# A change to a kernel

A Trainium2 kernel in Tile for eight cores. Each change is traced through the code before it is run; then its result is given, and at the end why.

## The inputs

From the reference program:

~~~python
D_MODEL = 1024
BATCH = 1
SEQ = 1024
DEPTH = 2
N_META = 16
N_MIXERS = 2
N_A_LAYERS = (DEPTH + 1) // 2
N_B_LAYERS = DEPTH // 2
SC_WIDTH = 3
D_RNN = 1280
RG_BLOCKS = 10
RG_BLOCK_DIM = D_RNN // RG_BLOCKS
RG_CONV_WIDTH = 4
RG_C = 8.0
D_FF = 2816
FFN_CONV_WIDTH = 3
RMS_EPS = 1e-6
kernel_name = "hybrid_shortconv_rglru_convffn"
_first_inputs = setup_float32
_narrow_inputs = setup_float32
~~~

The reference program's inputs, by name, type and shape, before any split over the cores:

~~~text
x: bfloat16 [1, 1024, 1024]
meta_tokens: bfloat16 [16, 1024]
norm_mix_g: bfloat16 [2, 1024]
norm_ffn_g: bfloat16 [2, 1024]
final_norm_g: bfloat16 [1024]
sc_w_in: bfloat16 [1, 1024, 3072]
sc_conv_w: bfloat16 [1, 3, 1024]
sc_w_out: bfloat16 [1, 1024, 1024]
rg_w_in: bfloat16 [1, 1024, 2560]
rg_conv_w: bfloat16 [1, 4, 1280]
rg_conv_b: bfloat16 [1, 1280]
rg_w_gate_a: bfloat16 [1, 10, 128, 128]
rg_b_gate_a: bfloat16 [1, 1280]
rg_w_gate_x: bfloat16 [1, 10, 128, 128]
rg_b_gate_x: bfloat16 [1, 1280]
rg_lambda: bfloat16 [1, 1280]
rg_w_out: bfloat16 [1, 1280, 1024]
ffn_w_up: bfloat16 [2, 1024, 5632]
ffn_conv_w: bfloat16 [2, 3, 5632]
ffn_w_down: bfloat16 [2, 2816, 1024]
~~~

## The kernel

This version passes the check below.

~~~python
import numpy as np
import concourse.bass as bass
from concourse import mybir
from concourse.libnrt import (
    PhysicalAddress,
    get_dma_mask_from_physical,
    logical_to_physical_core_id,
)
from concourse.kernels.custom_comms.operand import DstId, remote_transfer
from concourse.masks import make_identity
BF = mybir.dt.bfloat16
F32 = mybir.dt.float32
I32 = mybir.dt.int32
ACTF = mybir.ActivationFunctionType
OP = mybir.AluOpType
GROUPS = [list(range(8))]
EPS = 1e-6
NT = 272
CH = ((0, 144), (144, 272))
def input_shard_spec():
    return {
        "sc_conv_w": (None, None, "hbm"),
        "sc_w_out": (None, "hbm", None),
        "rg_conv_w": (None, None, "hbm"),
        "rg_conv_b": (None, "hbm"),
        "rg_w_gate_a": (None, "hbm", None, None),
        "rg_b_gate_a": (None, "hbm"),
        "rg_w_gate_x": (None, "hbm", None, None),
        "rg_b_gate_x": (None, "hbm"),
        "rg_lambda": (None, "hbm"),
        "rg_w_out": (None, "hbm", None),
        "ffn_w_down": (None, "hbm", None),
    }
def kernel(tc, ins, outs):
    nc = tc.nc
    x, meta, out = ins["x"], ins["meta_tokens"], outs[0]
    V, S, P, T = nc.vector, nc.scalar, nc.gpsimd, nc.tensor
    pid = nc.sync.partition_id()
    par = nc.sync.snap(pid % 2)
    grp = nc.sync.snap(pid // 2)
    table = np.zeros((8, 20), np.float32)
    for r in range(8):
        for q in range(8):
            table[r, q] = float(q % 2 == r % 2 and q // 2 < r // 2)
        table[r, 8:16] = 1 - table[r, 0:8]
        table[r, 16] = r % 2
        table[r, 17] = 1 - r % 2
        table[r, 18] = r // 2 == 0
        table[r, 19] = r // 2 != 0
    table_d = nc.inline_tensor(table, name="core_table")
    const = tc.sbuf_pool(name="const", bufs=1)
    wpool = tc.sbuf_pool(name="weights", bufs=1)
    apool = tc.sbuf_pool(name="acts", bufs=2)
    tpool = tc.sbuf_pool(name="temps", bufs=3)
    psum = tc.psum_pool(name="psum", bufs=1)
    with const as cp, wpool as wp, apool as ap, tpool as tp, psum as pp:
        def ps_up(name="pu"):
            return pp.tile([128, 512], F32, tag="up", bufs=5, name=name)
        def ps_dn(name="pd"):
            return pp.tile([128, 512], F32, tag="dn", bufs=2, name=name)
        def ps_st(name="pst"):
            return pp.tile([128, 512], F32, tag="st", bufs=1, name=name)
        recent = []
        def wload(dst, src, after=None):
            inst = nc.sync.dma_start(out=dst, in_=src)
            for dep in ([after] if after is not None else []) + recent[-4:-3]:
                tc.add_manual_dep(
                    inst.ins,
                    dep.ins.name,
                    mybir.DependencyInfo(mybir.DependencyClass.Sync, mybir.DependencyReason.DATA),
                    reason="bounded dma queue",
                )
            recent.append(inst)
        rows = 256
        xt = [ap.tile([128, 1024], BF, tag="o", bufs=2, name=f"x{c}") for c in range(2)]
        mt = ap.tile([32, 1024], BF, tag="hbf", bufs=1, name="mt")
        ctab = cp.tile([128, 20], F32, name="ctab")
        mrow = cp.tile([16, 128], BF, name="mrow")
        prow = cp.tile([68, 128], BF, name="prow")
        frow = [cp.tile([66, 256], BF, name=f"frow{l}") for l in range(2)]
        gfin = cp.tile([128, 1024], BF, name="gfin")
        nc.sync.dma_start(out=xt[0][:], in_=x[0, bass.ds(grp * rows, 128), :])
        nc.scalar.dma_start(out=mt[0:16, :], in_=meta[:, :])
        nc.scalar.dma_start(out=mrow[:], in_=ins["norm_mix_g"].rearrange("l (k p) -> (l k) p", p=128))
        nc.sync.dma_start(
            out=ctab[:], in_=table_d[bass.ds(pid, 1), :].broadcast_to([128, 20])
        )
        nc.sync.dma_start(out=mt[16:32, :], in_=x[0, bass.ds((grp + 3) % 4 * rows + 240, 16), :])
        small = [
            (0, ins["norm_ffn_g"].rearrange("l (k p) -> (l k) p", p=128)),
            (16, ins["sc_conv_w"][0].rearrange("t (k p) -> (t k) p", p=128)),
            (28, ins["rg_conv_w"][0].rearrange("t (k p) -> (t k) p", p=128)),
            (48, ins["rg_conv_b"].rearrange("o (k p) -> (o k) p", p=128)),
            (53, ins["rg_b_gate_a"].rearrange("o (k p) -> (o k) p", p=128)),
            (58, ins["rg_b_gate_x"].rearrange("o (k p) -> (o k) p", p=128)),
            (63, ins["rg_lambda"].rearrange("o (k p) -> (o k) p", p=128)),
        ]
        scin_d = ins["sc_w_in"][0].rearrange("(k p) e -> p k e", p=128)
        scin = [wp.tile([128, 8, 3, 256], BF, tag=f"W0_{q}", name=f"scin{q}") for q in range(2)]
        wload(xt[1][:], x[0, bass.ds(grp * rows + 128, 128), :])
        for q in range(2):
            for i in (1, 2, 0):
                for k in range(2):
                    wload(
                        scin[q][:, 4 * k : 4 * k + 4, i, :],
                        scin_d[:, 4 * k : 4 * k + 4, bass.ds(par * 512 + (i * 1024 + q * 256), 256)],
                    )
                if q == 0 and i == 1:
                    for r0, src in small:
                        nc.sync.dma_start(out=prow[r0 : r0 + src.shape[0], :], in_=src)
        for l in range(2):
            nc.sync.dma_start(
                out=frow[l][:],
                in_=ins["ffn_conv_w"][l].flatten().rearrange("(q s) -> q s", s=256),
            )
        scout = wp.tile([128, 4, 1024], BF, tag="S", name="scout")
        scout_d = ins["sc_w_out"][0].rearrange("(k p) e -> p k e", p=128)
        for q in range(4):
            wload(scout[:, q, :], scout_d[:, q, :])
        up_d = [ins["ffn_w_up"][l].rearrange("(k p) e -> p k e", p=128) for l in range(2)]
        dn_d = [ins["ffn_w_down"][l].rearrange("(k p) e -> p k e", p=128) for l in range(2)]
        def load_up(l):
            tiles = []
            for q in range(6):
                w = 256 if q < 5 else 128
                t = wp.tile([128, 8, 2, 256], BF, tag="up", bufs=6, name=f"up{l}_{q}")
                for i in range(2):
                    for k in range(2):
                        wload(
                            t[:, 4 * k : 4 * k + 4, i, :w],
                            up_d[l][:, 4 * k : 4 * k + 4, bass.ds(par * 1408 + (i * 2816 + q * 256), w)],
                        )
                tiles.append(t)
            return tiles
        def load_dn(l, after=None):
            ts = [wp.tile([128, 6, 1024], BF, tag=f"dn_{q}", name=f"dn{l}_{q}") for q in range(2)]
            for f in range(11):
                wload(ts[f // 6][:, f % 6, :], dn_d[l][:, f, :], after if f == 0 else None)
            return ts
        up0 = load_up(0)
        nc.sync.dma_start(
            out=gfin[:], in_=ins["final_norm_g"][:].unsqueeze(0).broadcast_to([128, 1024])
        )
        dn0 = load_dn(0)
        E = mybir.EngineType
        order = tc.manual_schedule(engines={E.PE, E.DVE, E.Activation, E.Pool})
        order.__enter__()
        ident = cp.tile([128, 128], BF, name="ident")
        make_identity(nc, ident[:])
        ones = cp.tile([128, 128], BF, name="ones")
        onec = cp.tile([128, 1], BF, name="onec")
        half = cp.tile([128, 128], BF, name="half")
        V.memset(ones[:], 1.0)
        V.memset(onec[:], 1.0 / 1024.0)
        V.tensor_scalar(out=half[:], in0=ident[:], scalar1=0.5, scalar2=None, op0=OP.mult)
        e0 = cp.tile([32, 16], BF, name="e0")
        recv = [[cp.tile([128, 8, CH[c][1] - CH[c][0]], BF, name=f"recv{s}_{c}") for c in range(2)] for s in range(2)]
        frecv = [[cp.tile([128, w], BF, name=f"frecv{c}{q}") for q, w in enumerate((512, 256, 256))] for c in range(2)]
        ag = cp.tile([128, 8, 10], F32, name="ag")
        for f in frecv[0] + frecv[1]:
            P.memset(f[:], 0.0)
        hT = cp.tile([128, 8, NT], BF, name="hT")
        pr = cp.tile([128, 84], F32, name="pr")
        cf = cp.tile([128, 5], F32, name="cf")
        hb = cp.tile([128, 10], F32, name="hb")
        G_MIX, G_FFN, SCW, RGW, RGB, BA, BX, LAM = 0, 16, 32, 44, 64, 69, 74, 79
        pend = []
        fw = [cp.tile([128, 6, 11], F32, name=f"fwsel{l}") for l in range(2)]
        def col(i):
            return pr[:, i : i + 1]
        def x_chunk(c, nm):
            s, e = CH[c]
            o = 16 if c == 0 else 0
            for kk in range(4):
                ps = ps_up("px")
                v = ps[:].rearrange("p (i n) -> p i n", i=2)
                for i in range(2):
                    ks = slice((2 * kk + i) * 128, (2 * kk + i) * 128 + 128)
                    T.matmul(v[:, i, o : o + 128], xt[c][:, ks], ident[:], start=i == 0, stop=c == 1 and i == 1)
                    if c == 0:
                        T.matmul(v[:, i, 0:16], mt[:, ks], e0[:], start=False, stop=i == 1)
                (S.copy if c else V.tensor_copy)(hT[:, 2 * kk : 2 * kk + 2, s:e], v[:, :, 0 : e - s])
                S.activation(nm.sq[:, 2 * kk : 2 * kk + 2, : e - s], v[:, :, 0 : e - s], ACTF.Square)
        def mix_params():
            ps = ps_st("ppm")
            T.matmul(ps[:, 0:16], mrow[:], ident[:16, :16], start=True, stop=True)
            V.tensor_copy(out=pr[:, 0:16], in_=ps[:, 0:16])
        def params():
            ps = ps_dn("ppr")
            T.matmul(ps[:, 0:68], prow[:], ident[:68, :68], start=True, stop=True)
            V.tensor_copy(out=pr[:, 16:84], in_=ps[:, 0:68])
        def ffn_params(l):
            full = cp.tile([128, 132], F32, name=f"fwfull{l}")
            fv = full[:].rearrange("p (q s) -> p q s", s=2)
            ps = ps_dn("pfw")
            for s in range(2):
                T.matmul(ps[:, 66 * s : 66 * s + 66], frow[l][:, s * 128 : s * 128 + 128], ident[:66, :66], start=s == 0, stop=s == 1)
            V.tensor_copy(out=fv, in_=ps[:, 0:132].rearrange("p (s q) -> p q s", s=2))
            sel = fw[l]
            f4 = full[:].rearrange("p (a b j) -> p a b j", b=2, j=11)
            V.tensor_tensor(out=sel[:], in0=f4[:, :, 1, :], in1=f4[:, :, 0, :], op=OP.subtract)
            V.scalar_tensor_tensor(
                out=sel[:], in0=sel[:], scalar=ctab[:, 16:17], in1=f4[:, :, 0, :], op0=OP.mult, op1=OP.add
            )
        sp = cp.tile([128, 5], F32, name="sp")
        def decay_logs():
            S.activation(sp[:], pr[:, LAM : LAM + 5], ACTF.Abs)
            S.activation(sp[:], sp[:], ACTF.Exp, scale=-1.0)
            S.activation(sp[:], sp[:], ACTF.Ln, bias=1.0)
        def decay_params():
            V.tensor_scalar(out=cf[:], in0=pr[:, LAM : LAM + 5], scalar1=-1.0, scalar2=0.0, op0=OP.mult, op1=OP.max)
            V.tensor_scalar(out=hb[:], in0=pr[:, BA : BA + 10], scalar1=0.5, scalar2=None, op0=OP.mult)
            V.tensor_tensor(out=cf[:], in0=cf[:], in1=sp[:], op=OP.add)
            V.tensor_scalar(out=cf[:], in0=cf[:], scalar1=-4.0, scalar2=None, op0=OP.mult)
        def rsqrt_newton(dst, src, n, eps=EPS):
            xe = tp.tile([128, 2], F32, tag="nx", bufs=2, name="nx")[:, :n]
            t = tp.tile([128, 2], F32, tag="nt", bufs=2, name="nt")[:, :n]
            pend.append(lambda: V.tensor_scalar(out=xe, in0=src, scalar1=eps, scalar2=None, op0=OP.add))
            pend.append(lambda: V.tensor_scalar(
                out=t.bitcast(I32), in0=xe.bitcast(I32), scalar1=1, scalar2=None, op0=OP.logical_shift_right
            ))
            pend.append(lambda: V.tensor_scalar(
                out=dst.bitcast(I32), in0=t.bitcast(I32), scalar1=-1.0, scalar2=float(0x5F3759DF),
                op0=OP.mult, op1=OP.add,
            ))
            for c3 in (3.0, 12.0):
                if n == 1:
                    pend.append(lambda: V.tensor_scalar(out=t, in0=xe, scalar1=dst, scalar2=dst, op0=OP.mult, op1=OP.mult))
                else:
                    pend.append(lambda: V.tensor_tensor(out=t, in0=dst, in1=dst, op=OP.mult))
                    pend.append(lambda: V.tensor_tensor(out=t, in0=t, in1=xe, op=OP.mult))
                pend.append(lambda c3=c3: V.scalar_tensor_tensor(out=dst, in0=t, scalar=-c3, in1=dst, op0=OP.add, op1=OP.mult))
        def step():
            if pend:
                pend.pop(0)()
        def flush():
            while pend:
                step()
        halo = [None]
        spare = cp.tile([128, 1], F32, name="spare")
        epst = cp.tile([128, 1], F32, name="epst")
        V.memset(epst[:], EPS)
        class Norm:
            def __init__(self, c, hal, gcol):
                self.c, self.hal, self.gcol = c, hal, gcol
                self.m = CH[c][1] - CH[c][0]
                self.o = hal
                self.n = self.m + self.o
            def new_squares(self):
                self.sq = ap.tile([128, 8, 144], BF, tag="sq", bufs=1, name="sq")
            def square(self, i):
                s, e = CH[self.c]
                n = self.m
                if i == 0:
                    self.new_squares()
                self.sq_inst = S.activation(self.sq[:, 4 * i : 4 * i + 4, :n], hT[:, 4 * i : 4 * i + 4, s:e], ACTF.Square)
            def squares(self):
                self.square(0)
                self.square(1)
            def scaled(self):
                s, e = CH[self.c]
                self.hg = ap.tile([128, 8, 144], BF, tag="hg", bufs=1, name="hg")
                for k in range(8):
                    P.tensor_scalar(
                        out=self.hg[:, k, : self.m], in0=hT[:, k, s:e], scalar1=col(self.gcol + k), scalar2=1.0,
                        op0=OP.mult, op1=OP.mult,
                    )
            def stats(self, table=False):
                c, n, sq = self.c, self.m, self.sq
                st = self.st = ps_st()
                nr = 1 if c else 2
                for k in range(8):
                    T.matmul(st[:, 0:1], sq[:, k, n - 128 : n], onec[:], start=k == 0, stop=k == 7)
                if c == 0:
                    for k in range(8):
                        T.matmul(st[:, 1:2], sq[:, k, 0:128], onec[:], start=k == 0, stop=k == 7)
                r = tp.tile([128, 2], F32, tag="rstd", bufs=2, name="rstd")
                scale = 0.0625
                if table:
                    scale = 1.0
                    S.activation(r[:, :nr], st[:, :nr], ACTF.Sqrt, bias=epst[:, 0:1])
                    pend.append(lambda: V.reciprocal(out=r[:, :nr], in_=r[:, :nr]))
                else:
                    rsqrt_newton(r[:, :nr], st[:, :nr], nr)
                dg = self.dg = tp.tile([128, 144], BF, tag="dg", bufs=2, name="dg")
                pend.append(lambda: V.tensor_scalar(out=dg[:, n - 128 : n], in0=ident[:], scalar1=r[:, 0:1], scalar2=scale, op0=OP.mult, op1=OP.mult))
                if c == 0:
                    pend.append(lambda: V.tensor_scalar(out=dg[:, 0:16], in0=ident[:, 0:16], scalar1=r[:, 1:2], scalar2=scale, op0=OP.mult, op1=OP.mult))
            def apply(self):
                c, n, o, hal = self.c, self.m, self.o, self.hal
                flush()
                hn = self.hn = ap.tile([128, 8, 148], BF, tag="hn", bufs=2, name="hn")
                T.matmul(self.st[:, 16 : 16 + n], ones[:], self.dg[:, :n], start=True, stop=True)
                rb = tp.tile([128, 144], BF, tag="rb", bufs=2, name="rb")
                S.copy(rb[:, :n], self.st[:, 16 : 16 + n])
                if c:
                    P.tensor_copy(out=hn[:, :, 0:hal], in_=halo[0][:, :, 0:hal])
                else:
                    P.memset(hn[:, :, 0:hal], 0.0)
                for i in range(2):
                    V.tensor_tensor(
                        out=hn[:, 4 * i : 4 * i + 4, o : o + n], in0=self.hg[:, 4 * i : 4 * i + 4, :n],
                        in1=rb[:, :n].unsqueeze(1).broadcast_to([128, 4, n]), op=OP.mult,
                    )
                if c == 0:
                    halo[0] = tp.tile([128, 8, 4], BF, tag="halo", bufs=2, name="halo")
                    P.tensor_copy(out=halo[0][:, :, 0:hal], in_=hn[:, :, 144 : 144 + hal])
            def all(self):
                self.squares()
                self.scaled()
                self.stats()
                self.apply()
        def center(src, n, w, bias=None):
            hal = len(w) - 1
            acc = tp.tile([128, 144], F32, tag="cacc", bufs=5, name="cacc")
            if bias is None:
                S.activation(acc[:, : n - hal], src[:, hal:n], ACTF.Copy, scale=w[hal])
            else:
                S.activation(acc[:, : n - hal], src[:, hal:n], ACTF.Identity, scale=w[hal], bias=bias)
            return acc
        def tap(dst, acc, src, n, w, sft):
            hal = len(w) - 1
            m = n - hal
            V.scalar_tensor_tensor(
                out=dst[:, :m], in0=src[:, hal - sft : n - sft], scalar=w[hal - sft], in1=acc[:, :m], op0=OP.mult, op1=OP.add
            )
            step()
        def send(cc, sem, src, dst):
            for arm in tc.SwitchCoreId([mybir.EngineType.Pool], n=128):
                ph = arm.pa.phys
                pa = PhysicalAddress.from_phys(ph ^ 1)
                cc.remote_dma_fused(
                    [
                        remote_transfer(
                            dst_ids=[DstId(rid=pa.rid, pnc=pa.pnc)],
                            dma_engine_mask=get_dma_mask_from_physical(ph, ph ^ 1),
                            remote_sem=sem.sem,
                            src=src,
                            dst=dst,
                        )
                    ]
                )
            cc.wait_inc(sem, 16, acquire=[dst])
        def residual(c, add, i):
            s, e = CH[c]
            V.tensor_tensor(
                out=hT[:, 4 * i : 4 * i + 4, s:e], in0=hT[:, 4 * i : 4 * i + 4, s:e],
                in1=add[:, 4 * i : 4 * i + 4, :], op=OP.add,
            )
        def out_proj(cc, sems, c, acts, wf, rcv, between=None):
            s, e = CH[c]
            n = e - s
            nf = len(acts)
            snd = ap.tile([128, 8, 144], BF, tag="snd", bufs=2, name="snd")
            sv = snd[:].rearrange("p k n -> p (k n)")[:, 0 : 8 * n].rearrange("p (k n) -> p k n", k=8)
            for half_ in range(2):
                if half_ and between is not None:
                    between()
                banks = [ps_dn(), ps_dn()]
                vs = [b[:].rearrange("p (i n) -> p i n", i=2) for b in banks]
                for fs in (range(nf - 2), range(nf - 2, nf)):
                    for q in range(2):
                        for i in range(2):
                            d = 4 * half_ + 2 * q + i
                            for f in fs:
                                T.matmul(vs[q][:, i, :n], wf(f, d), acts[f], start=f == 0 and i == 0, stop=f == nf - 1 and i == 1)
                        if fs[-1] == nf - 1:
                            dd = 4 * half_ + 2 * q
                            S.copy(sv[:, dd : dd + 2, :], vs[q][:, :, :n])
                if len(sems) == 2:
                    ks = slice(4 * half_, 4 * half_ + 4)
                    send(cc, sems[half_], sv[:, ks, :], rcv[:, ks, :])
            if len(sems) == 1:
                send(cc, sems[0], sv, rcv[:])
            def own():
                residual(c, sv, 0)
                residual(c, sv, 1)
            def pair():
                residual(c, rcv, 0)
                residual(c, rcv, 1)
            return own, pair, [lambda i=i: residual(c, rcv, i) for i in range(2)], [lambda i=i: residual(c, sv, i) for i in range(2)]
        def preload(fn):
            S.activation(spare[:], onec[:], fn)
        def diag(tiles, i):
            return tiles[i // 8][:, i % 8, :]
        def sc_up(nm, acts):
            hn, n, m = nm.hn, nm.n, nm.m
            late = []
            def finish(j, cv, b_sb):
                ps = ps_up()
                for t in range(3):
                    T.matmul(ps[:, :m], diag(sc_diag, 4 * t + j), cv[:, t : t + m], start=t == 0, stop=t == 2)
                a = ap.tile([128, 144], BF, tag=f"act{j}", name=f"act{j}")
                V.tensor_tensor(out=a[:, :m], in0=ps[:, :m], in1=b_sb[:, :m], op=OP.mult)
                step()
                acts.append(a[:, :m])
            for j in range(4):
                w = scin[j // 2]
                cs = slice(j % 2 * 128, j % 2 * 128 + 128)
                def mm(i):
                    ps = ps_up()
                    for k in range(8):
                        T.matmul(ps[:, :n], w[:, k, i, cs], hn[:, k, :n], start=k == 0, stop=k == 7)
                    return ps
                pc, pv, pb = mm(1), mm(2), mm(0)
                c_sb = tp.tile([128, 148], F32, tag="ta", name="c_sb")
                S.copy(c_sb[:, :n], pc[:, :n])
                cv = tp.tile([128, 148], BF, tag="tb", name="cv")
                V.tensor_tensor(out=cv[:, :n], in0=c_sb[:, :n], in1=pv[:, :n], op=OP.mult)
                step()
                b_sb = tp.tile([128, 144], F32, tag="cacc", bufs=5, name="b_sb")
                S.copy(b_sb[:, :m], pb[:, 2:n])
                if late:
                    finish(*late.pop())
                late.append((j, cv, b_sb))
                if j == 3:
                    finish(*late.pop())
                yield
        def ffn_up(nm, l, up, acts):
            hn, n, m = nm.hn, nm.n, nm.m
            late = []
            def silu(yg):
                sg = tp.tile([128, 144], BF, tag="sg", bufs=3, name="sg")
                S.activation(sg[:, :m], yg[:, :m], ACTF.Silu)
                return sg
            def mult(j, sg, yv):
                a = ap.tile([128, 144], BF, tag=f"act{j}", name=f"act{j}")
                V.tensor_tensor(out=a[:, :m], in0=sg[:, :m], in1=yv[:, :m], op=OP.mult)
                step()
                acts.append(a[:, :m])
            for j in range(11):
                w = up[j // 2]
                cs = slice(j % 2 * 128, j % 2 * 128 + 128)
                wt = [[fw[l][:, 2 * t + i, j : j + 1] for t in range(3)] for i in range(2)]
                pg, pv = ps_up(), ps_up()
                for i, ps in ((1, pv), (0, pg)):
                    for k in range(8):
                        T.matmul(ps[:, :n], w[:, k, i, cs], hn[:, k, :n], start=k == 0, stop=k == 7)
                av = center(pv, n, wt[1])
                tv = tp.tile([128, 144], F32, tag="tv", bufs=2, name="tv")
                S.activation(tv[:, :m], pv[:, 1 : n - 1], ACTF.Copy, scale=wt[1][1])
                ag_ = center(pg, n, wt[0])
                tap(av, av, pv, n, wt[1], 2)
                tap(ag_, ag_, pg, n, wt[0], 2)
                yv = tp.tile([128, 144], BF, tag="yv", bufs=4, name="yv")
                P.tensor_tensor(out=yv[:, :m], in0=av[:, :m], in1=tv[:, :m], op=OP.add)
                if late:
                    late[-1][1] = silu(late[-1][1])
                if len(late) == 2:
                    mult(*late.pop(0))
                else:
                    step()
                tap(ag_, ag_, pg, n, wt[0], 1)
                late.append([j, ag_, yv])
                if j == 10:
                    late[-1][1] = silu(late[-1][1])
                    while late:
                        mult(*late.pop(0))
                yield
        def drive(gen, ins_):
            for i, _ in enumerate(gen):
                for fn in ins_.get(i, ()):
                    fn()
        def dnw(ts):
            return lambda f, d: ts[f // 6][:, f % 6, d * 128 : d * 128 + 128]
        with tc.collective(
            replica_groups=GROUPS, shared_outs=[r[:] for rr in recv for r in rr] + [ag[:]], sems=9,
        ) as cc:
            V.tensor_scalar(out=e0[:], in0=ident[:32, :16], scalar1=ctab[:32, 18:19], scalar2=None, op0=OP.mult)
            V.scalar_tensor_tensor(out=e0[:], in0=ident[:32, 16:32], scalar=ctab[:32, 19:20], in1=e0[:], op0=OP.mult, op1=OP.add)
            na, nb = Norm(0, 2, G_MIX), Norm(1, 2, G_MIX)
            warm = ps_dn("warm")
            for k in range(33):
                T.matmul(warm[:, 0:128], ones[:], ones[:], start=k == 0, stop=k == 32)
            na.new_squares()
            x_chunk(0, na)
            mix_params()
            na.scaled()
            na.stats(True)
            flush()
            nb.new_squares()
            x_chunk(1, nb)
            params()
            na.apply()
            nb.scaled()
            sc_diag = [ap.tile([128, 8, 128], BF, tag=f"rg{t}0", bufs=1, name="sc_diag") for t in "ab"]
            for i in range(12):
                V.tensor_scalar(out=diag(sc_diag, i), in0=ident[:], scalar1=col(SCW + i), scalar2=None, op0=OP.mult)
            actA, actB = [], []
            scw = lambda f, d: scout[:, f, d * 128 : d * 128 + 128]
            drive(sc_up(na, actA), {0: [lambda: nb.stats(True), flush], 1: [nb.apply]})
            ffn_params(0)
            ffn_params(1)
            gb = sc_up(nb, actB)
            next(gb)
            ownA, addA, addsA, _ = out_proj(cc, cc.sems[0:1], 0, actA, scw, recv[0][0])
            na = Norm(0, 2, G_FFN)
            ownA()
            drive(gb, {0: [addA, na.squares, na.scaled], 1: [lambda: na.stats(True), flush]})
            ownB, addB, _, _ = out_proj(cc, cc.sems[1:2], 1, actB, scw, recv[0][1])
            na.apply()
            preload(ACTF.Silu)
            rw = wp.tile([128, 8, 640], BF, tag="W0_0", name="rw")
            gw = wp.tile([128, 8, 640], BF, tag="W0_1", name="gw")
            wa = wp.tile([128, 5, 128], BF, name="wa")
            wx = wp.tile([128, 5, 128], BF, name="wx")
            rgout = wp.tile([128, 5, 1024], BF, tag="S", name="rgout")
            rgin_d = ins["rg_w_in"][0].rearrange("(k p) e -> p k e", p=128)
            for q in range(2):
                wload(rw[:, 4 * q : 4 * q + 4, :], rgin_d[:, 4 * q : 4 * q + 4, bass.ds(par * 640 + 1280, 640)])
            wload(wa[:], ins["rg_w_gate_a"][0].rearrange("k i j -> i k j"))
            wload(wx[:], ins["rg_w_gate_x"][0].rearrange("k i j -> i k j"))
            for q in range(2):
                wload(gw[:, 4 * q : 4 * q + 4, :], rgin_d[:, 4 * q : 4 * q + 4, bass.ds(par * 640, 640)])
            rgout_d = ins["rg_w_out"][0].rearrange("(k p) e -> p k e", p=128)
            wload(rgout[:, 0:2, :], rgout_d[:, 0:2, :])
            wload(rgout[:, 2:5, :], rgout_d[:, 2:5, :])
            nb = Norm(1, 2, G_FFN)
            actA, actB = [], []
            rg_diag = [ap.tile([128, 16, 128], BF, tag="fo", bufs=1, name="rg_diag"), ap.tile([128, 8, 128], BF, tag="fs", bufs=1, name="rg_diag")]
            def build_diag(i):
                P.tensor_scalar(
                    out=rg_diag[i // 16][:, i % 16, :], in0=ident[:], scalar1=col(RGW + i), scalar2=1.0, op0=OP.mult, op1=OP.mult
                )
            def with_diags(first, ins_):
                for j in range(10):
                    ins_.setdefault(j, []).append(lambda j=j: build_diag(first + j))
                return ins_
            drive(ffn_up(na, 0, up0, actA), with_diags(0, {0: [ownB], 2: [addB, nb.squares, nb.scaled], 5: [nb.stats], 9: [nb.apply]}))
            gb = ffn_up(nb, 0, up0, actB)
            next(gb)
            ownA, addA, _, _ = out_proj(cc, cc.sems[2:3], 0, actA, dnw(dn0), recv[1][0])
            na = Norm(0, 3, G_MIX + 8)
            drive(gb, with_diags(10, {0: [ownA], 1: [addA, na.squares, na.scaled], 4: [na.stats], 8: [na.apply]}))
            decay_logs()
            preload(ACTF.Tanh)
            decay_params()
            _, _, addsB, ownsB = out_proj(cc, [cc.sems[3], cc.sems[7]], 1, actB, dnw(dn0), recv[1][1])
            up1 = load_up(1)
            pub = cp.tile([128, 10], F32, name="pub")
            ssum = cp.tile([128, 2, 5], F32, name="ssum")
            lt = cp.tile([128, 5], F32, name="lt")
            at = [ap.tile([128, 5, 144], F32, tag=f"rga{c}", bufs=1, name="rga") for c in range(2)]
            bt = [ap.tile([128, 5, 144], F32, tag=f"rgb{c}", bufs=1, name="rgb") for c in range(2)]
            thr = ap.tile([128, 5, 144], F32, tag="rgt", bufs=1, name="rgt")
            xx = ap.tile([128, 5, 144], F32, tag="rgx", bufs=1, name="rgx")
            zz_ = ap.tile([128, 5, 144], F32, tag="rgz", bufs=1, name="rgz")
            zz = [zz_, xx]
            sqr = [ap.tile([128, 5, 144], F32, tag="rgs", bufs=1, name="rgs"), thr]
            offload = (0, 2, 4)
            gates = [ap.tile([128, 5, 144], BF, tag=f"gate{c}", bufs=1, name="gate") for c in range(2)]
            def rg_in(nm, j):
                n = nm.n
                ps = ps_up()
                for k in range(8):
                    T.matmul(ps[:, :n], rw[:, k, j * 128 : j * 128 + 128], nm.hn[:, k, :n], start=k == 0, stop=k == 7)
                r = tp.tile([128, 148], BF, tag="tv", bufs=2, name="r")
                V.tensor_copy(out=r[:, :n], in_=ps[:, :n])
                step()
                return r
            def rg_conv(nm, j, r, on_dve):
                m = nm.m
                ps = ps_up()
                for t in range(4):
                    i = 5 * t + j
                    T.matmul(ps[:, :m], rg_diag[i // 16][:, i % 16, :], r[:, t : t + m], start=t == 0, stop=t == 3)
                u = tp.tile([128, 144], BF, tag="rgu", bufs=10, name="rgu")
                if on_dve:
                    V.tensor_scalar(out=u[:, :m], in0=ps[:, :m], scalar1=col(RGB + j), scalar2=None, op0=OP.add)
                else:
                    S.activation(u[:, :m], ps[:, :m], ACTF.Identity, bias=col(RGB + j))
                return u
            def rg_gates(nm, j, u):
                c, m = nm.c, nm.m
                ps = ps_dn()
                T.matmul(ps[:, 0:m], wa[:, j, :], u[:, :m], start=True, stop=False)
                T.matmul(ps[:, 256 : 256 + m], wx[:, j, :], u[:, :m], start=False, stop=True)
                acc = {"accum_out": ssum[:, 1, j : j + 1]} if c else {}
                S.activation(thr[:, j, :m], ps[:, :m], ACTF.Tanh, scale=0.5, bias=hb[:, j : j + 1], **acc)
                S.activation(bt[c][:, j, :m], ps[:, 256 : 256 + m], ACTF.Tanh, scale=0.5, bias=hb[:, 5 + j : 6 + j])
                P.tensor_scalar(
                    out=xx[:, j, :m], in0=thr[:, j, :m], scalar1=1.0, scalar2=cf[:, j : j + 1], op0=OP.add, op1=OP.mult
                )
            def rg_gated(nm, j, u):
                V.scalar_tensor_tensor(
                    out=bt[nm.c][:, j, : nm.m], in0=bt[nm.c][:, j, : nm.m], scalar=1.0, in1=u[:, : nm.m], op0=OP.add, op1=OP.mult
                )
            def rg_gelu(nm, j):
                m, o = nm.m, nm.o
                ps = ps_up()
                for k in range(8):
                    T.matmul(ps[:, :m], gw[:, k, j * 128 : j * 128 + 128], nm.hn[:, k, o : o + m], start=k == 0, stop=k == 7)
                S.activation(gates[nm.c][:, j, :m], ps[:, :m], ACTF.Gelu_apprx_tanh)
            def rg_decay(nm):
                c, m = nm.c, nm.m
                S.activation(at[c][:, :, :m], xx[:, :, :m], ACTF.Exp)
                S.activation(zz[c][:, :, :m], xx[:, :, :m], ACTF.Tanh, scale=-1.0)
            def rg_decay2(nm):
                c, m = nm.c, nm.m
                V.tensor_tensor(out=sqr[c][:, :, :m], in0=at[c][:, :, :m], in1=at[c][:, :, :m], op=OP.mult)
                V.scalar_tensor_tensor(
                    out=zz[c][:, :, :m], in0=sqr[c][:, :, :m], scalar=1.0, in1=zz[c][:, :, :m], op0=OP.add, op1=OP.mult
                )
            def rg_sum_a():
                V.tensor_reduce(out=ssum[:, 0, :], in_=thr[:, :, 14:144], axis=mybir.AxisListType.X, op=OP.add)
            def rg_mult(nm):
                c, m = nm.c, nm.m
                for js in (slice(0, 2), slice(2, 5)):
                    S.activation(zz[c][:, js, :m], zz[c][:, js, :m], ACTF.Sqrt, scale=0.25)
            def rg_input(nm, j, eng):
                c, m = nm.c, nm.m
                eng.tensor_tensor(out=bt[c][:, j, :m], in0=bt[c][:, j, :m], in1=zz[c][:, j, :m], op=OP.mult)
            hs1_ = []
            def rg_lead():
                V.tensor_scalar(out=bt[0][:, :, 0:14], in0=bt[0][:, :, 0:14], scalar1=ctab[:, 18:19], scalar2=None, op0=OP.mult)
            def rg_scan_a(j):
                if True:
                    V.tensor_tensor_scan(out=hs1_[0][:, j, :], data0=at[0][:, j, :], data1=bt[0][:, j, :], initial=0.0, op0=OP.mult, op1=OP.add)
            def rg_stages(nm, on_dve, us):
                r, u = {}, {}
                for i in range(8):
                    if i < 5:
                        r[i] = rg_in(nm, i)
                    if 1 <= i < 6:
                        u[i - 1] = rg_conv(nm, i - 1, r[i - 1], i - 1 < on_dve)
                    if i >= 3:
                        rg_gates(nm, i - 3, u[i - 3])
                    yield
                us.extend(u[j] for j in range(5))
            ca = cp.tile([128, 5, 9], F32, name="ca")
            cb = cp.tile([128, 5, 9], F32, name="cb")
            cs_ = cp.tile([128, 5, 9], F32, name="cs")
            P.memset(ca[:], 0.0)
            P.memset(cb[:], 0.0)
            nb = Norm(1, 3, G_MIX + 8)
            usA, usB = [], []
            drive(rg_stages(na, 0, usA), {
                0: [ownsB[0], addsB[0], lambda: nb.square(0), ownsB[1]],
                2: [addsB[1], lambda: nb.square(1), nb.scaled], 4: [nb.stats, flush], 6: [nb.apply],
            })
            rg_decay(na)
            dn1 = load_dn(1, nb.sq_inst)
            drive(rg_stages(nb, 3, usB), {})
            for j in range(5):
                rg_gated(na, j, usA[j])
            rg_lead()
            rg_sum_a()
            rg_decay2(na)
            for j in range(5):
                rg_gated(nb, j, usB[j])
            gat4 = [wp.tile([128, 2, 4, 512], BF, tag="W0_0", name="gat0")]
            P.memset(gat4[0][:], 0.0)
            V.scalar_tensor_tensor(out=lt[:], in0=ssum[:, 0, :], scalar=256.0, in1=ssum[:, 1, :], op0=OP.add, op1=OP.add)
            V.tensor_tensor(out=lt[:], in0=lt[:], in1=thr[:, :, 126], op=OP.subtract)
            V.tensor_tensor(out=lt[:], in0=lt[:], in1=thr[:, :, 127], op=OP.subtract)
            V.tensor_tensor(out=lt[:], in0=lt[:], in1=cf[:], op=OP.mult)
            rg_decay(nb)
            S.activation(pub[:, 0:5], lt[:], ACTF.Exp)
            rg_decay2(nb)
            rg_mult(na)
            rg_mult(nb)
            hs1_.append(ap.tile([128, 5, 144], F32, tag="rgs", bufs=1, name="hs1"))
            hs1 = hs1_[0]
            for j in (1, 3, 4):
                rg_input(na, j, P)
            for j in (3, 4):
                rg_input(nb, j, P)
            rg_input(na, 0, V)
            rg_scan_a(0)
            rg_input(na, 2, V)
            rg_scan_a(1)
            rg_scan_a(2)
            rg_scan_a(3)
            rg_scan_a(4)
            for j in range(3):
                rg_input(nb, j, V)
            hs2 = ap.tile([128, 5, 128], F32, tag="rgt", bufs=1, name="hs2")
            for j in range(5):
                V.tensor_tensor_scan(out=hs2[:, j, 0:126], data0=at[1][:, j, 0:126], data1=bt[1][:, j, 0:126], initial=hs1[:, j, 143:144], op0=OP.mult, op1=OP.add)
            V.tensor_copy(out=pub[:, 5:10], in_=hs2[:, :, 125])
            inc = cc.remote_dma_broadcast_einops(ag[:], pub[:], remote_sem=cc.sems[6], repeat="R p f -> S p R f")
            cc.wait_inc(cc.sems[6], inc, acquire=[ag[:]])
            for j in range(5):
                rg_gelu(na, j)
            for j in range(5):
                rg_gelu(nb, j)
            preload(ACTF.Sqrt)
            gat4.append(wp.tile([128, 2, 4, 512], BF, tag="W0_1", name="gat1"))
            gat = [gat4[c][:, h] for c in range(2) for h in range(2)]
            agv = ag[:].rearrange("p r (w j) -> p w j r", w=2)
            msk = ctab[:, 0:8].unsqueeze(1).broadcast_to([128, 5, 8])
            nmsk = ctab[:, 8:16].unsqueeze(1).broadcast_to([128, 5, 8])
            V.tensor_tensor(out=ca[:, :, 1:9], in0=agv[:, 0], in1=nmsk, op=OP.max)
            V.tensor_tensor(out=cb[:, :, 1:9], in0=agv[:, 1], in1=msk, op=OP.mult)
            V.tensor_tensor_scan(
                out=cs_[:].rearrange("p j r -> p (j r)"), data0=ca[:].rearrange("p j r -> p (j r)"),
                data1=cb[:].rearrange("p j r -> p (j r)"), initial=0.0, op0=OP.mult, op1=OP.add,
            )
            V.tensor_tensor(out=bt[0][:, :, 13], in0=bt[0][:, :, 13], in1=cs_[:, :, 8], op=OP.add)
            last = [0.0] * 5
            ys = []
            for c in range(2):
                acts = []
                m = CH[c][1] - CH[c][0]
                hsf = ap.tile([128, 5, 144], F32, tag=("rgs", "rgt")[c], bufs=1, name="hsf")
                for j in range(5):
                    hs = hsf[:, j, :]
                    V.tensor_tensor_scan(out=hs[:, :m], data0=at[c][:, j, :m], data1=bt[c][:, j, :m], initial=last[j], op0=OP.mult, op1=OP.add)
                    last[j] = hs[:, 143:144]
                    a = ap.tile([128, 144], BF, tag=f"act{j}", name=f"act{j}")
                    eng = P if j in (0, 2) else V
                    eng.tensor_tensor(out=a[:, :m], in0=hs[:, :m], in1=gates[c][:, j, :m], op=OP.mult)
                    acts.append(a[:, :m])
                ys.append(acts)
            rgw = lambda f, d: rgout[:, f, d * 128 : d * 128 + 128]
            _, _, addsA, ownsA = out_proj(cc, [cc.sems[4], cc.sems[8]], 0, ys[0], rgw, recv[0][0])
            na, nb = Norm(0, 2, G_FFN + 8), Norm(1, 2, G_FFN + 8)
            ownsA[0]()
            addsA[0]()
            na.square(0)
            ownsA[1]()
            def first_norm():
                addsA[1]()
                na.square(1)
                na.scaled()
            ownB, addB, _, _ = out_proj(cc, cc.sems[5:6], 1, ys[1], rgw, recv[0][1], first_norm)
            na.stats(True)
            flush()
            na.apply()
            preload(ACTF.Silu)
        actA, actB = [], []
        ins_ = {0: [ownB, addB, nb.squares, nb.scaled], 2: [nb.stats], 7: [nb.apply]}
        for q in range(4):
            ins_.setdefault(3 + q, []).append(lambda q=q: P.memset(gat4[1][:].rearrange("p h g d -> p (h g) d")[:, 2 * q : 2 * q + 2, :], 0.0))
        drive(ffn_up(na, 1, up1, actA), ins_)
        with tc.collective(
            replica_groups=GROUPS, shared_outs=[g[:] for g in gat4] + [f[:] for f in frecv[0] + frecv[1]], sems=10, stream="gather"
        ) as cg:
            def half_of(h):
                return slice(512 * h, 512 * h + 512)
            parts = ((0, 512), (512, 768), (768, 1024))
            class Final:
                def __init__(self, c, acts):
                    self.c = c
                    t0 = 16 + 128 * c
                    a0 = 16 if c == 0 else 0
                    pf = self.pf = [ps_dn("pf0"), ps_dn("pf1"), ps_up("pf2")]
                    fs = ap.tile([128, 1024], BF, tag="fs", bufs=1, name="fs")
                    self.o = ap.tile([128, 1024], BF, tag="o", bufs=2, name="o")
                    self.fo = ap.tile([128, 1024], F32, tag="fo", bufs=1, name="fo")
                    self.ss = tp.tile([128, 4], F32, tag="ss", name="ss")
                    for q, (lo, hi) in enumerate(parts):
                        for k in range(lo // 128, hi // 128):
                            T.matmul(pf[q][:, 128 * k - lo : 128 * k - lo + 128], hT[:, k, t0 : t0 + 128], half[:], start=128 * k == lo, stop=False)
                        for f in range(11):
                            T.matmul(pf[q][:, : hi - lo], acts[f][:, a0 : a0 + 128], dn1[f // 6][:, f % 6, lo:hi], start=False, stop=f == 10)
                        S.copy(fs[:, lo:hi], pf[q][:, : hi - lo])
                    for arm in tc.SwitchCoreId([mybir.EngineType.Pool], n=128):
                        ph = arm.pa.phys
                        pa = PhysicalAddress.from_phys(ph ^ 1)
                        r0 = 64 * (1 - ph % 2)
                        for q, (lo, hi) in enumerate(parts):
                            cg.remote_dma_fused(
                                [
                                    remote_transfer(
                                        dst_ids=[DstId(rid=pa.rid, pnc=pa.pnc)],
                                        dma_engine_mask=get_dma_mask_from_physical(ph, ph ^ 1),
                                        remote_sem=cg.sems[3 * c + q].sem,
                                        src=fs[r0 : r0 + 64, lo:hi],
                                        dst=frecv[c][q][r0 : r0 + 64, :],
                                    )
                                ]
                            )
                    for q in range(3):
                        cg.wait_inc(cg.sems[3 * c + q], 16, acquire=[frecv[c][q][:]])
                def total(self, q):
                    lo, hi = parts[q]
                    V.tensor_tensor(out=self.fo[:, lo:hi], in0=self.pf[q][:, : hi - lo], in1=frecv[self.c][q][:], op=OP.add)
                    S.activation(self.o[:, lo:hi], self.fo[:, lo:hi], ACTF.Square, accum_out=self.ss[:, q : q + 1])
                    if q == 0:
                        P.tensor_tensor(out=self.fo[:, lo:hi], in0=self.fo[:, lo:hi], in1=gfin[:, lo:hi], op=OP.mult)
                def mean(self):
                    V.tensor_tensor(out=self.ss[:, 3:4], in0=self.ss[:, 0:1], in1=self.ss[:, 1:2], op=OP.add)
                    V.tensor_scalar(out=self.ss[:, 3:4], in0=self.ss[:, 3:4], scalar1=1.0 / 1024.0, scalar2=EPS, op0=OP.mult, op1=OP.add)
                def scale(self, table):
                    rf = tp.tile([128, 1], F32, tag="rf", name="rf")
                    if table:
                        S.activation(rf[:], self.ss[:, 2:3], ACTF.Sqrt, bias=self.ss[:, 3:4], scale=1.0 / 1024.0)
                        pend.append(lambda: V.reciprocal(out=rf[:], in_=rf[:]))
                    else:
                        V.tensor_scalar(out=self.ss[:, 2:3], in0=self.ss[:, 2:3], scalar1=1.0 / 1024.0, scalar2=self.ss[:, 3:4], op0=OP.mult, op1=OP.add)
                        rsqrt_newton(rf[:], self.ss[:, 2:3], 1, 0.0)
                        pend.append(lambda: V.tensor_scalar(out=rf[:], in0=rf[:], scalar1=0.0625, scalar2=None, op0=OP.mult))
                    h0, h1 = slice(0, 512), slice(512, 1024)
                    def last():
                        V.scalar_tensor_tensor(out=self.o[:, h1], in0=self.fo[:, h1], scalar=rf[:, 0:1], in1=gfin[:, h1], op0=OP.mult, op1=OP.mult)
                        self.gather()
                    pend.append(lambda: S.activation(self.o[:, h0], self.fo[:, h0], ACTF.Copy, scale=rf[:, 0:1]))
                    pend.append(last)
                def gather(self):
                    c = self.c
                    for arm in tc.SwitchCoreId([mybir.EngineType.Pool], n=512):
                        ph, lg = arm.pa.phys, arm.logical
                        par_node = arm.node_id_4 & 1
                        r = lg % 8
                        def phys_of(q):
                            return logical_to_physical_core_id(lg % 128 - r + q, par_node, trn_type="TRN2")
                        dst = phys_of(0)
                        p0 = 64 * (r % 2)
                        for h in range(2):
                            cg.remote_dma_fused(
                                [
                                    remote_transfer(
                                        dst_ids=[DstId(rid=arm.pa.rid, pnc=PhysicalAddress.from_phys(dst).pnc)],
                                        dma_engine_mask=get_dma_mask_from_physical(ph, dst),
                                        remote_sem=cg.sems[6 + 2 * c + h].sem,
                                        src=self.o[p0 : p0 + 64, 512 * h : 512 * h + 512],
                                        dst=gat[2 * c + h][p0 : p0 + 64, r // 2, :],
                                    )
                                ]
                            )
                        if r == 0:
                            tot = sum(bin(get_dma_mask_from_physical(phys_of(q), dst)).count("1") for q in range(8))
                            for h in range(2):
                                cg.wait_inc(cg.sems[6 + 2 * c + h], tot, acquire=[gat[2 * c + h][:]])
            gb = ffn_up(nb, 1, up1, actB)
            next(gb)
            fa = Final(0, actA)
            drive(gb, {
                1: [lambda: fa.total(0)], 2: [lambda: fa.total(1), lambda: fa.total(2)], 3: [fa.mean, lambda: fa.scale(False)],
            })
            flush()
            preload(ACTF.Sqrt)
            fb = Final(1, actB)
            fb.total(0)
            fb.total(1)
            fb.mean()
            fb.total(2)
            fb.scale(True)
            flush()
        order.__exit__(None, None, None)
        out_v = out[0].rearrange("(g c p) (h d) -> c h p g d", g=4, c=2, h=2)
        for c in range(2):
            for h in range(2):
                nc.sync.dma_start(out=out_v[c, h], in_=gat[2 * c + h][:])
~~~

## The check

Each version is built for the chip and then run in the instruction-level simulator with its race detector on. The run must end, and the outputs must be finite and agree with the reference within bounds. A version can fail by a data race, a semaphore race, a deadlock, NaN or inf, wrong values, a read of memory that it has not written, or a refusal by the build. The simulator fills memory that was never written with NaN and refuses most reads of bytes that still belong to an earlier tile. Tile gives a tile its slot at its first write; tiles of one tag take their slots in the order in which the code first writes them, while other ready work may be reordered; a deadlock over slots is found when the kernel is built.

## Change 1, to the kernel above

~~~diff
--- before.py
+++ after.py
@@ -281,7 +281,7 @@
                     S.activation(r[:, :nr], st[:, :nr], ACTF.Sqrt, bias=epst[:, 0:1])
                     pend.append(lambda: V.reciprocal(out=r[:, :nr], in_=r[:, :nr]))
                 else:
-                    rsqrt_newton(r[:, :nr], st[:, :nr], nr)
+                    scale = 1.0; P.tensor_scalar(out=r[:, :nr], in0=st[:, :nr], scalar1=EPS, scalar2=-0.5, op0=OP.add, op1=OP.pow)
                 dg = self.dg = tp.tile([128, 144], BF, tag="dg", bufs=2, name="dg")
                 pend.append(lambda: V.tensor_scalar(out=dg[:, n - 128 : n], in0=ident[:], scalar1=r[:, 0:1], scalar2=scale, op0=OP.mult, op1=OP.mult))
                 if c == 0:
~~~

### Trace

1. The diff has one hunk, in `Norm.stats`, in the `else` branch taken when `table` is false. The call `rsqrt_newton(r[:, :nr], st[:, :nr], nr)`, which queued Vector closures in `pend`, is replaced by `scale = 1.0` and an immediate `P.tensor_scalar` with `out=r[:, :nr]` (SBUF, tag "rstd", F32, [128, 1 or 2]), `in0=st[:, :nr]`, `op0=OP.add`, `op1=OP.pow`. The tags "nx" and "nt" lose these users. No semaphore and no shape changes.

2. Which memory holds `st`? The line is `st = self.st = ps_st()`, and `ps_st` returns `pp.tile([128, 512], F32, tag="st", bufs=1, name=name)`. The pool `pp` is `psum`, made by `tc.psum_pool(name="psum", bufs=1)`. So `st` is a PSUM tile of 512 × 4 = 2048 bytes per partition, one bank. It is written by `T.matmul(st[:, 0:1], sq[:, k, n - 128 : n], onec[:], ...)`, which agrees, since TensorE writes only PSUM.

3. Which engine reads it now? `V, S, P, T = nc.vector, nc.scalar, nc.gpsimd, nc.tensor`, so `P` is GpSimd. The new instruction names the engine outright; it is not an engine-agnostic call that could be routed elsewhere. The Trainium skill's page on PSUM states that GpSimd has neither a read nor a write path to PSUM, and that an operation on that engine with a PSUM operand fails the compiler back end's verifier. The new `in0` is such an operand.

4. Do other `P` instructions of the kernel read PSUM, which would contradict step 3? `scaled` reads `hT` and writes `self.hg`, both SBUF. `apply` copies `halo[0]` and writes `hn`, SBUF. `ffn_up` adds `av` and `tv`; `tv` is first evacuated by `S.activation(tv[:, :m], pv[:, 1 : n - 1], ...)`, so the PSUM tile `pv` is not read by `P`. `build_diag` reads `ident`; `rg_gates` reads `thr`, filled by `S.activation` from `ps`. `total` has `P` read `fo` after Vector wrote it from `pf`. Every one keeps to SBUF, so none contradicts the finding.

5. Is the branch ever traced? `stats(True)` takes the other arm. The calls without an argument are `5: [nb.stats]` and `4: [na.stats]` in the layer 0 FFN, `4: [nb.stats, flush]` in `rg_stages`, and `2: [nb.stats]` in the last FFN. First trip: in `drive(ffn_up(na, 0, up0, actA), ...)`, at i = 5, `nb` has c = 1, so `nr` = 1 and the operand is `st[:, 0:1]`. A middle trip is `na.stats` with c = 0, `nr` = 2, operand `st[:, 0:2]`. The last is `nb.stats` at i = 2 of `ffn_up(na, 1, ...)`, again one column. All four are emitted unconditionally at build time, each with a PSUM input.

6. Would the arithmetic be right otherwise? The old path's constants 3.0 and 12.0 leave a factor of 16, undone by `scale = 0.0625`. The power −0.5 gives the inverse root directly, so `scale = 1.0` agrees, as in the table arm. The two `dg` closures capture `scale` after the assignment, and read `r` from SBUF. No value fault appears here.

7. Would order be sound? `P` writes `r` at once, and the `dg` closures on Vector are appended afterwards, so the write precedes the reads in traced order and Tile adds the semaphores. `step()` calls merely find fewer entries, and `apply` begins with `flush()`. `Final.scale` still calls `rsqrt_newton`, with both "nx" and "nt" intact. The "st" bank with bufs=1 has this reader before the later `T.matmul(self.st[:, 16 : 16 + n], ...)`, an order Tile tracks. No cycle is visible.

8. Could a run-time fault come before a refusal? An illegal engine and memory pairing is a property of the instruction itself, checked when the kernel is built for the chip, and the build precedes simulation. Whether GpSimd accepts `OP.pow` is a matter the Trainium skill does not say; the verdict does not need it.

9. Weighing: the arithmetic and the ordering close; the PSUM operand on GpSimd does not, and it is certain on every schedule at four call sites. The forecast is that the build refuses the kernel at the first `nb.stats` without the table.

Verdict before the run: the build refuses it (chance of passing: 3 in 100).

### Result

The version was refused by the build.

~~~text
AssertionError: tensor_scalar on nc.gpsimd: op0=add and op1=pow must each be one of bypass, add, subtract, mult, max, min, is_equal, is_gt, is_ge, is_le, is_lt, the Pool engine's TENSOR_SCALAR op set (neuron-cc: NCC_IXCG966 "Instruction engine check failed (Pool)"; a bit-vector op pair is a Vector-engine-only form there, NCC_IBIR766). not_equal and the bit-vector ops run on nc.vector.tensor_scalar; divide, pow, mod and abs_max on neither engine's tensor_scalar
~~~

## Trying a fix

The message names `tensor_scalar` on GpSimd with op0=add and op1=pow, and lists the operations that engine takes; pow is not among them. The only `OP.pow` in the version is on the changed line in `Norm.stats`, first traced at `5: [nb.stats]` of the layer 0 FFN. Step 8 left that operation open. The message also rules pow out on Vector's `tensor_scalar`, so changing the engine alone does not help. The same line reads the PSUM tile `st`, which GpSimd cannot reach, as step 3 found. A repair can supply (st + EPS) to the power -0.5, unscaled, on an engine that reads PSUM, without the queued Newton chain. ScalarE does: `Ln` with bias `epst`, then `Exp` with scale -0.5. Both faults sit on this one line.

~~~diff
--- before.py
+++ after.py
@@ -282,5 +282,7 @@
                     pend.append(lambda: V.reciprocal(out=r[:, :nr], in_=r[:, :nr]))
                 else:
-                    scale = 1.0; P.tensor_scalar(out=r[:, :nr], in0=st[:, :nr], scalar1=EPS, scalar2=-0.5, op0=OP.add, op1=OP.pow)
+                    scale = 1.0
+                    S.activation(r[:, :nr], st[:, :nr], ACTF.Ln, bias=epst[:, 0:1])
+                    S.activation(r[:, :nr], r[:, :nr], ACTF.Exp, scale=-0.5)
                 dg = self.dg = tp.tile([128, 144], BF, tag="dg", bufs=2, name="dg")
                 pend.append(lambda: V.tensor_scalar(out=dg[:, n - 128 : n], in0=ident[:], scalar1=r[:, 0:1], scalar2=scale, op0=OP.mult, op1=OP.mult))
~~~

exp(-0.5 · ln(st + EPS)) is the inverse root, so `scale = 1.0` stays right. `Ln`, `Exp` and the bias `epst` are already used on ScalarE, which may read PSUM. Both writes of `r` precede the queued `dg` closures in traced order, and the "rstd" slots are freed as in the table arm. The new risks are the added changes of activation table and a small rounding difference, which should be slight beside the bf16 rounding of `dg`. Chance of passing: 88 in 100.

The patched version passed the check.

The run confirms that the patched line builds and that its values and order pass in the simulator; the patched version was not run on a chip. The patch cures the fault: neither `pow` nor a GpSimd read of `st` is left. It keeps the immediate root with `scale = 1.0`, but gives up the change's move to GpSimd, since both instructions are on ScalarE. No other printed line needs the same mend.

## Why change 1 failed

The rule that decides the case comes from the message: each operator of a `tensor_scalar` must be in the op set of the engine that is to run it. Before the change, `rsqrt_newton` protected these lines: its closures ran on Vector, which may read the PSUM tile `st`, and built the root from add, shift and multiply forms. The GpSimd read of `st` would break a second rule, but no run tested it alone.

On a chip. The build refuses this version, so no program exists and nothing reaches a chip.

The trace in hindsight. A cause other than the one the build reported led to a right forecast. Steps 2, 3 and 9 decided on the PSUM operand, while the message reports the operator. Step 8 set the reported cause aside with "the verdict does not need it". The second fault is real by the Trainium skill's page on PSUM. Steps 5 and 6 hold on recount: four non-table `stats` calls, `nr` of 1 or 2, and the factor of 16 left by 3.0 and 12.0.

To carry over. When a change moves arithmetic to a `tensor_scalar` on Pool or Vector, check each operator against that engine's op set for that instruction form, as well as the memory of each operand.
